# A change to a kernel

A Trainium2 kernel in raw Bass. Each change is traced through the code before it is run; then its result is given, and at the end why.

## The inputs

From the reference program:

~~~python
D_MODEL = 1024
BATCH = 1
SEQ = 256
DEPTH = 2
HEAD_DIM = 64
SWA_Q_HEADS = 8
SWA_KV_HEADS = 2
SWA_WINDOW = 128
SWA_BLOCK = 128
MOBA_HEADS = 8
MOBA_BLOCK = 256
MOBA_TOPK = 3
MOBA_Q_CHUNK = 128
GLA_HEADS = 4
GLA_DK = 64
GLA_DV = 128
GLA_GATE_RANK = 16
GLA_GATE_TEMP = 16.0
GLA_CHUNK = 64
N_BRANCH = 3
SWA_OUT_W = SWA_Q_HEADS * HEAD_DIM
MOBA_OUT_W = MOBA_HEADS * HEAD_DIM
GLA_OUT_W = GLA_HEADS * GLA_DV
D_FF = 2816
N_EXPERTS = 8
TOP_K = 2
D_FF_EXPERT = 1408
RMS_EPS = 1e-6
N_DENSE = (DEPTH + 1) // 2
N_MOE = DEPTH // 2
IN_WIDTHS = (SWA_Q_HEADS * HEAD_DIM, SWA_KV_HEADS * HEAD_DIM, SWA_KV_HEADS * HEAD_DIM,
             MOBA_HEADS * HEAD_DIM, MOBA_HEADS * HEAD_DIM, MOBA_HEADS * HEAD_DIM,
             GLA_HEADS * GLA_DK, GLA_HEADS * GLA_DK, GLA_HEADS * GLA_DV, GLA_HEADS * GLA_DV,
             GLA_GATE_RANK, N_BRANCH * D_MODEL)
IN_TOTAL = sum(IN_WIDTHS)
kernel_name = 'hybrid_swa_moba_gla_moe_block'
_drawn_inputs = setup_inputs
def setup_inputs(seed: int = 0) -> dict:
    key = jax.random.key(seed)
    ks = jax.random.split(key, 20)
    f32 = jnp.float32
    def nrm(k, shape, scale):
        return jax.random.normal(k, shape, f32) * scale
    def gain(k, shape):
        return 1.0 + 0.02 * jax.random.normal(k, shape, f32)
    return {
        'x': nrm(ks[0], (BATCH, SEQ, D_MODEL), 1.0),
        'norm1_g': gain(ks[1], (DEPTH, D_MODEL)),
        'w_in': nrm(ks[2], (DEPTH, D_MODEL, IN_TOTAL), D_MODEL ** -0.5),
        'swa_sinks': nrm(ks[3], (DEPTH, SWA_Q_HEADS), 0.5),
        'gla_w_gate': nrm(ks[4], (DEPTH, GLA_GATE_RANK, GLA_HEADS * GLA_DK), GLA_GATE_RANK ** -0.5),
        'gla_b_gate': nrm(ks[5], (DEPTH, GLA_HEADS * GLA_DK), 0.1),
        'gla_norm_g': gain(ks[6], (DEPTH, GLA_OUT_W)),
        'w_branch_a': nrm(ks[7], (DEPTH, SWA_OUT_W, D_MODEL), SWA_OUT_W ** -0.5),
        'w_branch_b': nrm(ks[8], (DEPTH, MOBA_OUT_W, D_MODEL), MOBA_OUT_W ** -0.5),
        'w_branch_c': nrm(ks[9], (DEPTH, GLA_OUT_W, D_MODEL), GLA_OUT_W ** -0.5),
        'w_o': nrm(ks[10], (DEPTH, D_MODEL, D_MODEL), D_MODEL ** -0.5),
        'norm2_g': gain(ks[11], (DEPTH, D_MODEL)),
        'ffn_w_gate': nrm(ks[12], (N_DENSE, D_MODEL, D_FF), D_MODEL ** -0.5),
        'ffn_w_up': nrm(ks[13], (N_DENSE, D_MODEL, D_FF), D_MODEL ** -0.5),
        'ffn_w_down': nrm(ks[14], (N_DENSE, D_FF, D_MODEL), D_FF ** -0.5),
        'moe_router': nrm(ks[15], (N_MOE, D_MODEL, N_EXPERTS), D_MODEL ** -0.5),
        'moe_w_gate': nrm(ks[16], (N_MOE, N_EXPERTS, D_MODEL, D_FF_EXPERT), D_MODEL ** -0.5),
        'moe_w_up': nrm(ks[17], (N_MOE, N_EXPERTS, D_MODEL, D_FF_EXPERT), D_MODEL ** -0.5),
        'moe_w_down': nrm(ks[18], (N_MOE, N_EXPERTS, D_FF_EXPERT, D_MODEL), D_FF_EXPERT ** -0.5),
        'final_norm_g': gain(ks[19], (D_MODEL,)),
    }
def setup_inputs(seed=0):
    import zlib
    import numpy as np
    out = dict(_drawn_inputs(seed))
    spreads = {}
    factors = {}
    for name, (base, spread) in spreads.items():
        noise = np.random.default_rng([zlib.crc32(name.encode()), seed]).standard_normal(out[name].shape)
        drawn = base * np.exp(spread * noise) if base else spread * noise
        out[name] = jnp.asarray(drawn.astype(out[name].dtype))
    for name, factor in factors.items():
        out[name] = (out[name] * factor).astype(out[name].dtype)
    return out
~~~

## The kernel

This version passes the check below. Parts that the changes do not touch are left out, as marked.

~~~python
from contextlib import ExitStack
import concourse.bass as bass
from concourse import mybir
F32 = mybir.dt.float32
F32R = mybir.dt.float32r
U32 = mybir.dt.uint32
I32 = mybir.dt.int32
ALU = mybir.AluOpType
ACT = mybir.ActivationFunctionType
AX = mybir.AxisListType
P = 128
T, D, LAYERS = 256, 1024, 2
TT = T // P
KD = D // P
# ... lines 15 to 18 left out
F, FE, NE = 2816, 1408, 8
# ... lines 20 to 37 left out
GATE_BLOCKS = [(0, 2), (2, 3), (5, 3), (8, 3), (11, 3), (14, 3), (17, 3), (20, 2), (22, 2)]
# ... lines 39 to 50 left out
FT, FET = F // P, FE // P
DK = 3
HALF = D // 2
QUARTER = D // 4
# ... lines 55 to 62 left out
def mixer_steps(l):
# ... lines 64 to 68 left out
    return out + [("wo" if l else "wof", s) for s in range(3)]
def dense_steps():
    return [(n, c) for c in range(NF) for n in ("gate", "up")] + [("down", j) for j in range(len(DOWN))]
# ... lines 72 to 75 left out
BEHIND = {("C0", 0): 0, ("branch", 7): 0, ("branch", 8): 0, ("wof", 2): 1, ("down", DOWN_END[0]): 0, ("down", DOWN_END[1]): 0}
STEPS = {l: mixer_steps(l) + ([("norm2", 0)] + dense_steps() if l == 0 else [("xT", 0)]) for l in range(LAYERS)}
def sizes(step):
# ... lines 79 to 95 left out
    if name in ("wo", "wof", "gate", "up"):
        return 2, ((FCOLS if name in ("gate", "up") else OCOLS)[i][1] // P + 1) // 2, 0, 0
    assert name == "down"
    return 1, 4 if i == 0 else 0, 0, 0
FIRST = {}
# ... lines 101 to 107 left out
NORM_PIECES = [[], [], [], OCOLS, [(0, HALF), (HALF, HALF)]]
# ... lines 109 to 111 left out
def squares_before(m):
    return sum(TT * len(pieces) for pieces in NORM_PIECES[:m])
# ... lines 114 to 124 left out
Y_BANKS = 2 * sum((w // P + 1) // 2 for _, w in OCOLS)
def y_banks(l, s):
    return Y_BANKS * l + Y_BANKS // 2 + sum((w // P + 1) // 2 for _, w in OCOLS[:s + 1])
def branch_banks(l, i):
    return Y_BANKS * l + sum((OCOLS[j % 3][1] // P + 1) // 2 for j in range(3, i + 1))
RING, LEAD = 5, 3
CAP = 4 * SW
BANKS = 4
HEAVY, LIGHT = 96, 64
OV = HEAVY - LIGHT
SLOTS = HEAVY + LIGHT
# ... lines 136 to 138 left out
HALF_E = FE // 2
SLAB = HALF_E // 2
OV_SLAB = 384
OV_CUTS = (((0, 384, 0), (384, 320, 0)), ((0, 320, 64), (320, 384, 0)))
TURNED = 5
STATIC = NE // 2 - 2
KQ = KD // 2
DQ = (FET + 1) // 2
E_UNITS = []
for _h in range(2):
    for _q in range(KQ):
        E_UNITS += [(which, e, 2 * _q, 2, HALF_E * _h, HALF_E) for which in ("gate", "up") for e in range(2)]
for _k in range(FET):
    E_UNITS += [("down", e, _k, 1, 0, D) for e in range(2)]
CHUNK = 8 * 2 * HALF_E
assert CHUNK == FET * D
CHUNK_AT = (CHUNK, 2 * CHUNK, 0)
def e_place(u):
    turn, at = (0, u) if u < 24 else (1, u - 24)
    if turn == 0 or at < 8:
        chunk, j, size = at // 8, at % 8, 2 * HALF_E
    else:
        chunk, j, size = 1 + (at - 8) // FET, (at - 8) % FET, D
    if chunk == 2:
        return CHUNK_AT[2] + CHUNK - size * (j + 1), size
    return CHUNK_AT[chunk] + size * j, size
def e_before(u):
    a, n = e_place(u)
# ... lines 167 to 175 stand in the diff
for _l in range(LAYERS):
    for _s in STEPS[_l]:
        _u, _b, _, _ = sizes(_s)
        for _n in range(_b):
            _end = FIRST[_l, _s][0] + _u - 1 if _s[0] != "down" else FIRST[_l, ("down", DOWN_END[_n // 2])][0]
            LAST_UNIT[FIRST[_l, _s][1] + _n] = _end
def dense_blocks():
    out = []
    for l in range(LAYERS):
        for name, i in STEPS[l]:
# ... lines 186 to 190 left out
            elif name in ("wo", "wof"):
# ... lines 192 to 194 left out
            elif name == "down":
                out.append(("ffn_w_down", l // 2) + GROUPS[DOWN[i][0]] + (HALF * DOWN[i][1], HALF))
    return out
def expert_blocks():
    return [(which, k0, k, c0, c) for which, e, k0, k, c0, c in E_UNITS if e == 0]
def starts(blocks):
    at, out = 0, {}
    for b in blocks:
        out[b] = at
        at += P * b[-3] * b[-1]
    return out
def build(nc, t):
    with ExitStack() as ctx:
        scope = [ctx]
        def sb(name, shape, dt=F32):
            return scope[0].enter_context(nc.sbuf_tensor(name, [P] + shape, dt))
        def sem(name):
            return ctx.enter_context(nc.semaphore(name))
        x = sb("x", [TT, D])
        def under(make):
            outer, scope[0] = scope[0], ExitStack()
            made = make()
            scope[0].close()
            scope[0] = outer
            return made
# ... lines 220 to 223 left out
            scope[0] = outer
            return a, sb(name_b, shape, F32R)
        def expert_buffers():
            squared, rows = in_one_place("squared", "rows", [3, CAP])
            return {
                "squared": squared, "rows": rows,
                "xe": sb("xe", [KD, SLOTS]),
# ... lines 231 to 236 stand in the diff
                "lg": sb("lg", [TT, NE]), "oh1": sb("oh1", [TT, NE]), "oh2": sb("oh2", [TT, NE]), "place": sb("place", [TT, NE]),
                "picked": sb("picked", [TT, NE], F32R), "ti": sb("ti", [8, TT]),
                "eslot": sb("eslot", [TT, NE]), "ecomb": sb("ecomb", [TT, NE]), "pcomb": sb("pcomb", [TT, POSITIONS]),
                "want": sb("want", [NE - 2]), "cmp": sb("cmp", [NE - 2, NE - 2]), "cmp2": sb("cmp2", [TT, NE - 2, NE - 2]),
                "one": sb("one", [8, NE]), "ids_f": sb("ids_f", [POSITIONS + 2]),
                "xl": sb("xl", [2, TT, LISTED]),
            }
        eb = under(expert_buffers)
# ... lines 245 to 249 left out
        sinks = sb("sinks", [LAYERS * SWA_H])
        router, r_gain = sb("router", [KD, NE]), sb("r_gain", [KD + 3, NE])
        least = sb("least", [NE, NE])
        nrm = sb("nrm", [8, TT])
        gn = sb("gn", [8, 2 * GH])
        g_row = sb("g_row", [D])
        pslots, pscale = sb("pslots", [TT, POSITIONS + 2]), sb("pscale", [TT, POSITIONS + 2, 4], F32R)
# ... lines 257 to 263 stand in the diff
        normg = sb("normg", [BW])
        tri16 = sb("tri16", [P])
        sb("tri16_end", [P])
        tri1, ones = sb("tri1", [P], F32R), sb("ones", [P], F32R)
        xhat = sb("xhat", [TT, D])
        hT_hi, hT_lo = sb("hT_hi", [KD, T], F32R), sb("hT_lo", [KD, T], F32R)
        start = ExitStack()
# ... lines 271 to 309 left out
        squared, rows = eb["squared"], eb["rows"]
        xe, sel, selT = eb["xe"], eb["sel"], eb["selT"]
        ehid, ehid2, ehT, ehT2 = eb["ehid"], eb["ehid2"], eb["ehT"], eb["ehT2"]
        y_hi, y_lo, y2 = eb["y_hi"], eb["y_lo"], eb["y2"]
        sg_e, sg2_e = eb["sg"], eb["sg2"]
        lg, oh1, oh2, place, picked, ti = (eb[n] for n in ("lg", "oh1", "oh2", "place", "picked", "ti"))
        eslot, ecomb, pcomb, want, cmp, cmp2 = (eb[n] for n in ("eslot", "ecomb", "pcomb", "want", "cmp", "cmp2"))
        one, ids_f, xl = (eb[n] for n in ("one", "ids_f", "xl"))
# ... lines 318 to 321 left out
        out_rows = final[:, 0:TT * D].rearrange("p (a b) -> p a b", a=TT)
        x_gain = final[:, TT * D:TT * D + TT * HALF].rearrange("p (a b) -> p a b", a=TT)
# ... lines 324 to 327 left out
        ps = ctx.enter_context(nc.psum_tensor("ps", [P, 2 * BANKS, 512], F32))
        s_x = [sem(f"s_x{h}") for h in range(3)]
        s_first, first_hi, first_lo = sem("s_first"), sem("first_hi"), sem("first_lo")
        in_hi, in_lo, sq_done, sq_folded = sem("in_hi"), sem("in_lo"), sem("sq_done"), sem("sq_folded")
        rstd_ready, diag_ready = sem("rstd_ready"), sem("diag_ready")
        silu_done, prod_done, prod_hi, prod_lo = sem("silu_done"), sem("prod_done"), sem("prod_hi"), sem("prod_lo")
        s_gain, s_small = sem("s_gain"), sem("s_small")
        s_normg = sem("s_normg")
        normg_used = sem("normg_used")
        s_grow = sem("s_grow")
        loaded = [sem(f"loaded{i}") for i in range(RING)]
        loaded_e = [sem(f"loaded_e{i}") for i in range(len(E_UNITS) // 2)]
        hi_done, lo_done, w_used = sem("hi_done"), sem("lo_done"), sem("w_used")
        ident_ready, consts, aT_zero, wg_zero = sem("ident_ready"), sem("consts"), sem("aT_zero"), sem("wg_zero")
        pool_seq = sem("pool_seq")
        aux_done = sem("aux_done")
        proj_free = [sem(f"proj_free{i}") for i in range(BANKS)]
        aux_free = [sem(f"aux_free{i}") for i in range(BANKS)]
        part_hi = sem("part_hi")
        dseq, aseq = sem("dseq"), sem("aseq")
        sq_sum, mean_sq, root = sem("sq_sum"), sem("mean_sq"), sem("root")
        z_ln, b_ready, b_exp, gla_qk = sem("z_ln"), sem("b_ready"), sem("b_exp"), sem("gla_qk")
        gn_sum, gn_mean, gn_root, oc_ready = sem("gn_sum"), sem("gn_mean"), sem("gn_root"), sem("oc_ready")
        state_ready = sem("state_ready")
        q_max, q_exp, q_prob = sem("q_max"), sem("q_exp"), sem("q_prob")
        y_ready, y_hi_done, y_lo_done, gates_done = sem("y_ready"), sem("y_hi_done"), sem("y_lo_done"), sem("gates_done")
        router_ready, picked_ready, diff_ready, e_ready = (
            sem("router_ready"), sem("picked_ready"), sem("diff_ready"), sem("e_ready"))
# ... lines 356 to 361 stand in the diff
        hid_filled, sg_ready, hid_ready = sem("hid_filled"), sem("sg_ready"), sem("hid_ready")
        turn0_read, turn1_read = sem("turn0_read"), sem("turn1_read")
        y_filled, y_hi_ready, y_split = sem("y_filled"), sem("y_hi_ready"), sem("y_split")
        added_filled, added = sem("added_filled"), sem("added")
        x_gain_ready, row_scale_ready = sem("x_gain_ready"), sem("row_scale_ready")
        out_ready, out_ready_a, s_out = sem("out_ready"), sem("out_ready_a"), sem("s_out")
        block = ctx.enter_context(nc.Block())
        def slot(n, part, size):
            return {"raw": raw, "hi": w_hi, "lo": w_lo}[part][:, (n - UNITS0) % RING, 0:size]
        def unit(n, part, k, w):
            return slot(n, part, k * w).rearrange("p (k c) -> p k c", k=k)
        def load_of(n):
# ... lines 374 to 383 stand in the diff
        def aux_bank(n):
            return ps[:, BANKS + n % BANKS, :]
        def projected(eng, n):
            eng.wait_ge(w_used, LAST_UNIT[n] + 1)
        def aux_filled(eng, n):
            eng.wait_ge(aux_done, n + 1)
        def proj_read(eng, n):
# ... lines 391 to 393 left out
        def slab_read(eng, l, name):
            first = FIRST[l, (name, 0)][1]
            for b in range(len(SLABS[name][2])):
                proj_read(eng, first + b)
# ... lines 398 to 404 left out
        def block_of(row, at, k, c):
            return row[at:at + P * k * c].rearrange("(p k c) -> p k c", p=P, k=k)
# ... lines 407 to 411 left out
        def _(sp):
            src0, _, w0 = static_units[0]
            sp.dma_start(unit(0, "raw", 4, w0)[:, 0:2, :], src0[:, 0:2, :]).then_inc(s_first, 16)
            for q, (k0, k1) in enumerate(((0, 2), (2, 4), (4, 8))):
                if q == 2:
                    sp.dma_start(unit(0, "raw", 4, w0)[:, 2:4, :], src0[:, 2:4, :]).then_inc(load_of(0)[0], 16)
                sp.dma_start(xf[:, k0:k1, :], t["x"][:, k0:k1, :]).then_inc(s_x[q], 16)
            def load(n, src, k, w):
                if n >= RING:
                    sp.wait_ge(w_used, n - RING + 1)
                sp.dma_start(unit(n, "raw", k, w), src).then_inc(load_of(n)[0], 16)
            def expert_load(u, experts, first=False):
                which, e, k0, k, c0, c = E_UNITS[u]
                src = block_of(t["experts"][experts[e]], expert_at[which, k0, k, c0, c], k, c)
                sp.dma_start(e_unit(u, first), src).then_inc(loaded_e[u // 2], 16)
            free_later = {name: units for units, name in E_FREE_LATER}
            early_at = FIRST[1, ("branch", 4)][0]
            for n, (src, k, w) in enumerate(static_units):
                if n == early_at:
                    sp.wait_ge(aux_done, FIRST[1, ("V3", 0)][2] + 2)
                if early_at <= n < early_at + len(free_later["v"]):
                    expert_load(free_later["v"][n - early_at], (0, 1))
                for u, step, kh, branch in E_STAGED:
                    if n == FIRST[1, step][0] + kh:
                        sp.wait_ge(y_ready, branch_banks(1, branch))
                        expert_load(u, (0, 1))
                if n:
                    load(n, src, k, w)
                if n == RING - 1:
                    sp.wait_ge(wg_zero, 1)
                    sp.dma_start(wg[0:GRANK, :, :], t["gla_w_gate"].rearrange("l r c -> r l c")).then_inc(s_small, 16)
                    sp.dma_start(wg[GRANK:GRANK + 1, :, :], t["gla_b_gate"].unsqueeze(0)).then_inc(s_small, 16)
                    sp.dma_start(sinks[:, :], t["swa_sinks"].rearrange("l h -> (l h)").partition_broadcast(P)).then_inc(s_small, 16)
                    sp.dma_start(router[:, :, :], t["router"]).then_inc(s_small, 16)
                    sp.dma_start(normg[:, :], t["gla_norm_g"][0].partition_broadcast(P)).then_inc(s_normg, 16)
                if n == FIRST[1, ("C4", 0)][0] + 1:
                    sp.wait_ge(normg_used, 1)
                    sp.dma_start(normg[:, :], t["gla_norm_g"][1].partition_broadcast(P)).then_inc(s_normg, 16)
            sp.wait_ge(y_ready, 2 * Y_BANKS)
# ... lines 451 to 471 stand in the diff
                    sp.wait_ge(e_used, i * E_GROUPS + at)
                    expert_load(u, experts)
            for tt in range(TT):
                sp.wait_ge(out_ready, tt + 1)
                sp.dma_start(t["out"][0, tt * P:(tt + 1) * P, HALF:D], out_rows[:, tt, HALF:D]).then_inc(s_out, 16)
            sp.wait_ge(s_out, 16 * 2 * TT)
        @block.gpsimd
        def _(pool):
# ... lines 480 to 514 left out
            pool.memset(r_gain[:, KD:KD + 3, :], 0.0)
            pool.tensor_tensor(r_gain[:, 0:KD, :], router[:, :, :],
                               gain[:, 3 * KD:4 * KD].unsqueeze(2).broadcast_to([P, KD, NE]), ALU.mult).then_inc(router_ready, 1)
            pool.wait_ge(w_used, FIRST[1, ("norm", 0)][0])
            pool.memset(buf["cg"][:, :, :], 1.0)
            pool.memset(aT[:, :, :, :], 0.0).then_inc(aT_zero, 1)
            pool.memset(pslots[:, :, :], 0.0)
# ... lines 522 to 531 stand in the diff
                pool.tensor_tensor(x_gain[:, tt, :], x[:, tt, 0:HALF], g_row[:, 0:HALF], ALU.mult).then_inc(x_gain_ready, 1)
        @block.scalar
        def _(act):
            seq = [0]
            def link(ins):
                seq[0] += 1
                ins.then_inc(aseq, 1)
# ... lines 539 to 552 left out
            def exponentials(l, quad):
                act.wait_ge(q_max, 4 * l + quad + 1)
                sm = xhat[:, :, :].rearrange("p a b -> p (a b)")
                for h in range(4):
                    for tt in range(TT):
                        at, w = 3 * P * h + P * tt, P * (tt + 1)
                        ins = act.activation(sm[:, at:at + w], sm[:, at:at + w], ACT.Exp,
# ... lines 560 to 569 left out
            def y_high(l, s):
                k0, k1 = OCOLS[s][0] // P, sum(OCOLS[s]) // P
# ... lines 572 to 593 left out
            def slab_added(eng, s):
                first = FIRST[1, ("wo", s)][1]
                for b, _, _ in bank_blocks(first, OCOLS[s][1] // P):
                    proj_read(eng, b)
            act.dma_start(gain[:, :], t["gain"]).then_inc(s_gain, 16)
            for l in range(LAYERS):
                if l:
                    act.dma_start(g_row[:, :], t["final_norm_g"].partition_broadcast(P)).then_inc(s_grow, 16)
                for step in STEPS[l]:
                    name, i = step
                    n, p, a, _ = FIRST[l, step]
                    if name in ("wo", "wof") and i == 0:
# ... lines 606 to 610 left out
                    if (name, i) in (("kdT", 0), ("wof", 1), ("wo", 1), ("down", DOWN_END[0] - 1)):
# ... lines 612 to 640 left out
                    elif name == "wof":
                        for b, _, _ in bank_blocks(p, OCOLS[i][1] // P):
                            proj_read(act, b)
                        k0, k1 = OCOLS[i][0] // P, sum(OCOLS[i]) // P
                        input_hi(1, k0, k1)
                        input_squares(k0, k1)
                    elif name == "down" and i in DOWN_END.values():
                        h = DOWN[i][1]
                        d = FIRST[0, ("down", 0)][1] + 2 * h
# ... lines 650 to 667 left out
                    elif name in SLABS:
                        if name in ("G6", "G7", "G8"):
                            g = int(name[1]) - 1
                            first = 0 if name == "G6" else GATE_BLOCKS[g][0]
                            slab_read(act, l, f"G{g}")
                            some = gates[:, first:sum(GATE_BLOCKS[g]), :]
                            act.activation(some, some, ACT.Sigmoid).then_inc(gates_done, 1)
                        for b, bank in enumerate(SLABS[name][2]):
# ... lines 676 to 679 left out
                            for c, w, dst, at in PIECES[name]:
                                func = ACT.Silu if dst == "cr" else ACT.Copy
                                ins = act.activation(buf[dst][:, tt, at:at + w], proj_bank(p + b)[:, c:c + w], func,
# ... lines 683 to 688 left out
                    elif step == ("branch", 0):
                        slab_read(act, l, "G8")
                        some = gates[:, GATE_BLOCKS[8][0]:sum(GATE_BLOCKS[8]), :]
# ... lines 692 to 727 left out
                    elif name == "wo" and i:
# ... lines 729 to 746 left out
            def gathered(i):
                for g in range(3):
                    act.wait_ge(xe_filled, i * 3 + g + 1)
                    for k in range(3 * g, min(3 * g + 3, KD)):
                        at = (k - 3 * g) * SLOTS
                        ins = act.activation(xe[:, k, :], ps[:, 2 + g, at:at + SLOTS], ACT.Copy,
# ... lines 753 to 758 left out
            last = act.value_load(ids[0:1, POSITIONS + 1:POSITIONS + 2], min_val=NE // 2 - 1, max_val=POSITIONS // 2 - 1)
            def gated(i):
                act.wait_ge(scale_ready, i + 1)
                for half in range(2):
                    for s in range(2):
                        act.wait_ge(hid_filled, i * 4 + 2 * half + s + 1)
                        act.activation(sg_e[:, s, :], ps[:, 2 * s, 0:SLAB], ACT.Silu, scale=slot_scale[:, 1:2]).then_inc(sg_ready, 1)
                    act.wait_ge(e_used, i * E_GROUPS + KQ * (half + 1))
                    act.activation(sg2_e[2 * OV:4 * OV, :], ps[0:2 * OV, 4, 0:OV_SLAB], ACT.Silu,
                                   scale=slot_scale[0:2 * OV, 3:4]).then_inc(sg_ready, 1)
            def weighted(h):
                act.activation(y_hi[:, h * HALF:(h + 1) * HALF], ps[:, 5 + h, :], ACT.Copy,
                               scale=slot_scale[:, 0:1]).then_inc(y_hi_ready, 1)
            def weighted_over():
                for h in range(2):
                    for q in range(2):
                        rows = slice(OV * (2 * h + q), OV * (2 * h + q + 1))
                        ins = act.activation(y2[rows, h, q * QUARTER:(q + 1) * QUARTER], ps[rows, 7, 0:QUARTER], ACT.Copy,
                                             scale=slot_scale[rows, 2:3])
                    ins.then_inc(y_hi_ready, 1)
            def full_pass(i):
                gated(i)
                for h in range(2):
                    act.wait_ge(y_filled, i * 2 + h + 1)
                    weighted(h)
# ... lines 784 to 789 stand in the diff
                full_pass(i)
            gated(last)
            sqrt_table()
            act.wait_ge(y_filled, last * 2 + 1)
            weighted_over()
            act.wait_ge(y_filled, last * 2 + 2)
            weighted(0)
            act.wait_ge(y_filled, last * 2 + 3)
            act.activation(ehid[:, 0:HALF], ps[:, 6, :], ACT.Copy, scale=slot_scale[:, 0:1]).then_inc(y_hi_ready, 1)
# ... lines 799 to 804 left out
            for tt in range(TT):
                act.wait_ge(x_gain_ready, tt + 1)
                act.activation(out_rows[:, tt, 0:HALF], x_gain[:, tt, :], ACT.Copy, scale=nrm[:, 4, tt:tt + 1]).then_inc(out_ready_a, 1)
            for tt in range(TT):
                act.wait_ge(out_ready_a, tt + 1)
                act.dma_start(t["out"][0, tt * P:(tt + 1) * P, 0:HALF], out_rows[:, tt, 0:HALF]).then_inc(s_out, 16)
        @block.vector
        def _(dve):
# ... lines 813 to 866 left out
            def token_scale(m, a):
                aux_filled(dve, a)
                dve.tensor_scalar(nrm[:, 3, :], aux_bank(a)[:, 0:TT], 1.0 / D, EPS, ALU.mult, ALU.add).then_inc(mean_sq, 1)
# ... lines 870 to 881 left out
            def y_rest(l, s):
                k0, k1 = OCOLS[s][0] // P, sum(OCOLS[s]) // P
                dve.wait_ge(y_hi_done, 3 * l + s + 1)
                dve.tensor_tensor(hT_lo[:, k0:k1, :], xT[:, k0:k1, :], hT_hi[:, k0:k1, :].bitcast(F32), ALU.subtract).then_inc(y_lo_done, 1)
            def product_lo(c):
                c0, w = FCOLS[c]
                dve.wait_ge(prod_hi, c + 1)
                cols = slice(c0 // P, (c0 + w) // P)
                dve.tensor_tensor(hidT_lo[:, cols, :], hu[:, 0:w // P, :], hidT_hi[:, cols, :].bitcast(F32),
# ... lines 891 to 897 left out
            def mean_square(m):
# ... lines 899 to 903 left out
                dve.tensor_scalar(nrm[:, 3, :], nrm[:, 3 if pieces > 1 else 0, :], 1.0 / D, EPS, ALU.mult, ALU.add).then_inc(mean_sq, 1)
            for l in range(LAYERS):
                for step in STEPS[l]:
# ... lines 907 to 953 left out
                    elif name in SLABS:
                        for b, bank in enumerate(SLABS[name][2]):
                            if bank[0] == "t":
                                continue
                            _, _, blocks, dst, at = bank
                            projected(dve, p + b)
                            rows = GRANK if bank[0] == "g" else P
                            dve.tensor_tensor(buf[dst][0:rows, at:at + blocks, :], bank_of(p + b, blocks)[0:rows],
# ... lines 962 to 1075 left out
                    elif name == "wo":
# ... lines 1077 to 1079 left out
                        for b, j, blocks in bank_blocks(p, k1 - k0):
                            projected(dve, b)
                            cols = slice(k0 + j, k0 + j + blocks)
                            dve.tensor_tensor(xT[:, cols, :], bank_of(b, blocks), xf[:, cols, :], ALU.add).then_inc(proj_free[b % BANKS], 1)
                    elif name == "xT":
                        rows_lo(1, 1)
                    elif name == "wof":
                        k0, k1 = OCOLS[i][0] // P, sum(OCOLS[i]) // P
                        for b, j, blocks in bank_blocks(p, k1 - k0):
                            projected(dve, b)
                            cols = slice(k0 + j, k0 + j + blocks)
                            dve.tensor_tensor(xf[:, cols, :], bank_of(b, blocks), xf[:, cols, :], ALU.add).then_inc(proj_free[b % BANKS], 1)
# ... lines 1092 to 1108 left out
                    elif name == "down":
                        if i == 0:
                            product_lo(NF - 1)
                        if i in DOWN_END.values():
                            h = DOWN[i][1]
                            d = FIRST[0, ("down", 0)][1] + 2 * h
                            for g in range(2):
                                projected(dve, d + g)
                                cols = slice(4 * h + 2 * g, 4 * h + 2 * g + 2)
                                dve.tensor_tensor(xf[:, cols, :], bank_of(d + g, 2), xf[:, cols, :], ALU.add).then_inc(proj_free[(d + g) % BANKS], 1)
# ... lines 1119 to 1140 left out
            dve.tensor_scalar(picked[:, :, :], place[:, :, :], 1.5, None, ALU.is_lt).then_inc(picked_ready, 1)
            for tt in range(TT):
                rows_lo(2, tt)
            def select(slot):
# ... lines 1145 to 1147 left out
                dve.tensor_tensor(sel[:, :, P:2 * P].rearrange("p t (g c) -> p t g c", g=4),
                                  iota[:, LIGHT + 1:HEAVY + 1].unsqueeze(1).unsqueeze(1).broadcast_to([P, TT, 4, OV]),
                                  slot(0, 1).unsqueeze(3).broadcast_to([P, TT, 4, OV]), ALU.is_equal).then_inc(sel_ready, 1)
# ... lines 1151 to 1182 left out
            dve.tensor_copy(ids[:, POSITIONS:POSITIONS + 2], ids_f[:, POSITIONS:POSITIONS + 2]).then_inc(iters_ready, 1)
# ... lines 1184 to 1195 left out
            dve.tensor_copy(ids[:, 2:POSITIONS], ids_f[:, 2:POSITIONS]).then_inc(route_ready, 1)
# ... lines 1197 to 1239 left out
            def add_rows(i):
                for g in range(4):
# ... lines 1242 to 1244 left out
                    dve.tensor_tensor(xs_, ps[:, 5 + g % 3, :], xs_, ALU.add).then_inc(added, 1)
# ... lines 1246 to 1292 left out
            def turned1(i):
                dve.wait_ge(hid_ready, i * 6 + 6)
                turn_main(TURNED, FET).then_inc(turn1_read, 1)
# ... lines 1296 to 1298 left out
            def rest(h):
                cols = slice(h * HALF, (h + 1) * HALF)
                dve.scalar_tensor_tensor(out=y_lo[:, cols], in0=ps[:, 5 + h, :], scalar=slot_scale[:, 0:1],
                                         in1=y_hi[:, cols].bitcast(F32), op0=ALU.mult, op1=ALU.subtract).then_inc(y_split, 1)
            def rest_over(h):
                for q in range(2):
                    rows, other = (slice(OV * (2 * g + q), OV * (2 * g + q + 1)) for g in (h, 1 - h))
                    cols = slice(q * QUARTER, (q + 1) * QUARTER)
# ... lines 1307 to 1341 left out
            for h in range(2):
                for tt in range(TT):
                    dve.wait_ge(added_filled, last * 4 + 4 + 2 * h + tt + 1)
                    xs_ = x[:, tt, h * HALF:(h + 1) * HALF]
                    dve.tensor_tensor(xs_, ps[:, LAST_BANKS[h][tt], :], xs_, ALU.add).then_inc(x_sum, 1)
# ... lines 1347 to 1350 left out
            for tt in range(TT):
                dve.scalar_tensor_tensor(out=out_rows[:, tt, HALF:D], in0=x[:, tt, HALF:D], scalar=nrm[:, 4, tt:tt + 1],
                                         in1=g_row[:, HALF:D], op0=ALU.mult, op1=ALU.mult).then_inc(out_ready, 1)
        @block.tensor
        def _(pe):
# ... lines 1356 to 1371 left out
            def plain(out, lhsT, rhs, start=True, stop=True):
                return pe.matmul(out, lhsT, rhs, start=start, stop=stop, skip_group_check=True)
# ... lines 1374 to 1376 left out
            def slab_added(s):
                first = FIRST[1, ("wo", s)][1]
                for b, _, _ in bank_blocks(first, OCOLS[s][1] // P):
                    proj_read(pe, b)
            def token_rows(s):
                c0, w = OCOLS[s]
                slab_added(s)
                for tt in range(TT):
# ... lines 1385 to 1387 left out
                    at = tt * w if s == 2 else 0
# ... lines 1389 to 1404 left out
            def spread_scale(m, a):
# ... lines 1406 to 1409 left out
                plain(aux_bank(a + 1)[:, 0:T], ones[:, :].bitcast(F32), diag).then_inc(aux_done, 1)
            for l in range(LAYERS):
                for step in STEPS[l]:
# ... lines 1413 to 1529 left out
                    elif name[0] == "S":
# ... lines 1531 to 1537 left out
                        for hh in range(4):
# ... lines 1539 to 1546 left out
                            plain(aux_bank(a + hh)[:, P:3 * P], q[:, P:T], k).then_inc(aux_done, 1)
                    elif name[0] == "P":
                        pe.wait_ge(q_prob, 4 * l + int(name[1]) + 1)
                        for hh in range(4):
                            aux_take(a + hh)
                            for blk in range(3):
                                at = (3 * hh + blk) * P
                                sm = xhat[:, :, :].rearrange("p a b -> p (a b)")
                                ins = pe.transpose(aux_bank(a + hh)[:, blk * P:(blk + 1) * P], sm[:, at:at + P], ident[:, :])
                            ins.then_inc(aux_done, 1)
                    elif name[0] == "V":
# ... lines 1558 to 1565 left out
                        for g in range(2):
                            aux_take(a + g)
                            for tt in range(TT):
                                for hh in (2 * g, 2 * g + 1):
# ... lines 1570 to 1572 left out
                                    for d in range(0, DH, 32):
                                        rows = slice(64 * (hh % 2) + d, 64 * (hh % 2) + d + 32)
                                        ins = plain(aux_bank(a + g)[rows, tt * P:T], v[:, d:d + 32], keys, start=tt == 0, stop=tt == 1)
                            ins.then_inc(aux_done, 1)
                    elif name == "branch":
# ... lines 1578 to 1585 left out
                        for k in range(4):
                            for blk in range(blocks):
                                if k == 0 and blk % 2 == 0:
                                    proj_take(p + blk // 2)
                                cols = slice(blk * P, (blk + 1) * P)
                                ins = feature_major(proj_bank(p + blk // 2)[:, (blk % 2) * T:(blk % 2 + 1) * T], oT_hi[:, b, k, :],
                                                    oT_lo[:, b, k, :], wh[:, k, cols], wl[:, k, cols], k == 0 and blk % 2 == 0, k == 3)
# ... lines 1593 to 1599 left out
                    elif name in ("wo", "wof", "gate", "up"):
                        blocks = (FCOLS if name in ("gate", "up") else OCOLS)[i][1] // P
                        hi, lo = (h2_hi, h2_lo) if name in ("gate", "up") else (hT_hi, hT_lo)
                        for kh in range(2):
                            unit_ready(n + kh)
                            wh, wl = unit(n + kh, "hi", 4, blocks * P), unit(n + kh, "lo", 4, blocks * P)
                            for kk in range(4):
# ... lines 1607 to 1609 left out
                                if step in (("wo", 0), ("wof", 0)):
                                    y_part(l, k)
                                for b in range(blocks):
                                    if k == 0 and b % 2 == 0:
                                        proj_take(p + b // 2)
                                    cols = slice(b * P, (b + 1) * P)
                                    ins = feature_major(proj_bank(p + b // 2)[:, (b % 2) * T:(b % 2 + 1) * T], hi[:, k, :], lo[:, k, :],
                                                        wh[:, kk, cols], wl[:, kk, cols], k == 0 and b % 2 == 0, k == KD - 1)
                                if kk == 3:
                                    ins.then_inc(w_used, 1)
                                if name == "wo" and i and k == 3:
# ... lines 1621 to 1625 left out
                    elif name == "down":
                        d = FIRST[l, ("down", 0)][1]
# ... lines 1628 to 1630 left out
                        wh, wl = unit(n, "hi", kn, HALF), unit(n, "lo", kn, HALF)
                        for kk in range(kn):
                            k = k0 + kk
                            for b in range(4):
# ... lines 1635 to 1637 left out
                                cols = slice(b * P, (b + 1) * P)
                                ins = feature_major(proj_bank(q)[:, (b % 2) * T:(b % 2 + 1) * T], hidT_hi[:, k, :], hidT_lo[:, k, :],
                                                    wh[:, kk, cols], wl[:, kk, cols], k == 0 and b % 2 == 0, k == FT - 1)
                        ins.then_inc(w_used, 1)
            a = ROUTER_AUX
            def logits(ks):
                for k in ks:
                    g = k % 4
                    ins = plain(aux_bank(a)[g * OV:(g + 1) * OV, 0:T], r_gain[:, k:k + 4, :].rearrange("p a b -> p (a b)"), xT[:, k, :],
                                start=k < 4, stop=k >= 4)
                return ins
            def keep_hot(bank, n, w):
                for _ in range(n):
                    plain(bank[:, 0:w], ident[:, :], e_unit(0)[:, 0, 0:w])
            idle = proj_bank(FIRST[1, ("wo", 1)][1])
# ... lines 1653 to 1668 left out
            plain(bank[:, 0:NE], tri1[:, :], picked[:, 0, :])
            plain(bank[:, NE:2 * NE], tri1[:, :], picked[:, 1, :], stop=False)
            plain(bank[:, NE:2 * NE], ones[:, :], picked[:, 0, :], start=False)
            plain(bank[:, 2 * NE:3 * NE], ones[:, :], picked[:, 0, :], stop=False)
            plain(bank[:, 2 * NE:3 * NE], ones[:, :], picked[:, 1, :], start=False).then_inc(aux_done, 1)
            keep_hot(idle, 2, 256)
            def gather(first=False):
                for g in range(3):
                    if first:
                        pe.wait_ge(h_lo_ready, TT * (g + 1))
                    if first and g == 2:
                        aux_read(pe, ROUTER_AUX + 1)
                    for k in range(3 * g, min(3 * g + 3, KD)):
                        out = ps[:, 2 + g, (k - 3 * g) * SLOTS:(k - 3 * g + 1) * SLOTS]
                        for n in range(4):
                            part, tt = n // 2, n % 2
                            ins = plain(out, row_part(part, g, tt)[:, (k - 3 * g) * P:(k - 3 * g + 1) * P], sel[:, tt, 0:SLOTS], start=n == 0, stop=n == 3)
                    ins.then_inc(xe_filled, 1)
            def scatter(g, bank=None):
                tt, h = g // 2, g % 2
                out, tokens, cols = ps[:, 5 + g % 3 if bank is None else bank, :], slice(tt * P, (tt + 1) * P), slice(h * HALF, (h + 1) * HALF)
                plain(out, selT[:, 0, tokens], y_hi[:, cols], stop=False)
                plain(out, selT[:, 0, tokens], y_lo[:, cols], start=False, stop=False)
                plain(out, selT[:, 1, tokens], y2[:, h, :], start=False).then_inc(added_filled, 1)
            def expert_ready(u, i):
                pe.wait_ge(loaded_e[u // 2], i * 32 + 32)
            def quads(bank, w, lhsT, rhs, first, last, order=range(4)):
                for g in order:
                    ins = plain(ps[g * OV:(g + 1) * OV, bank, 0:w], lhsT[:, g * OV:(g + 1) * OV], rhs[g // 2], first, last)
                return ins
            def hidden(half, q, i, first=False):
                u = (half * KQ + q) * 4
                units = [e_unit(u + n, first) for n in range(4)]
                ks = (2 * q, 2 * q + 1)
                for s in range(2):
                    cols = slice(s * SLAB, (s + 1) * SLAB)
# ... lines 1705 to 1708 left out
                    for kind in range(2):
                        if s == 0:
                            expert_ready(u + 2 * kind, i)
                        for kk, k in enumerate(ks):
                            ins = quads(2 * s + kind, SLAB, xe[:, k, 0:P], [units[2 * kind + e][:, kk, cols] for e in range(2)],
                                        k == 0, k == KD - 1, (0, 2, 1, 3) if half else (1, 3, 0, 2))
                    if q == KQ - 1:
# ... lines 1716 to 1720 left out
                for kk, k in enumerate(ks):
                    for w, s in sorted((OV_CUTS[half][s][1], s) for s in range(2)):
                        c0, _, at = OV_CUTS[half][s]
                        for kind in range(2):
                            g = 2 * kind + s
                            ins = plain(ps[g * OV:(g + 1) * OV, 4, at:at + w], xe[:, k, P:SLOTS],
                                        units[2 * kind][:, kk, c0:c0 + w], k == 0, k == KD - 1)
                ins.then_inc(e_used, 1)
            def slot_scales(i):
                pe.wait_ge(added, i * 4 + 2)
                for part, n in ((0, 2), (1, 1)):
                    for tt in range(TT):
# ... lines 1733 to 1765 stand in the diff
                    for g in range(3):
                        scatter(g)
                    pe.wait_ge(added, i * 4 + 1)
                    scatter(3)
                    slot_scales(i)
                hidden(0, 0, i)
                hidden(0, 1, i)
                hidden(0, 2, i)
                if first:
# ... lines 1775 to 1777 left out
            def second_half(i, first=False):
                for q in range(KQ):
                    hidden(1, q, i, first)
                pe.wait_ge(scale_ready, i + 1)
                pe.wait_ge(added, i * 4 + 4)
                pe.wait_ge(turn0_read, i * 3 + 3)
            pe.wait_ge(sel_ready, 1)
            gather(first=True)
            pe.wait_ge(moe_zero, 1)
            def full_pass(i, first=False):
# ... lines 1788 to 1794 stand in the diff
                full_pass(i, i == 0)
            pe.wait_ge(iters_ready, 1)
            last = pe.value_load(ids[0:1, POSITIONS + 1:POSITIONS + 2], min_val=NE // 2 - 1, max_val=POSITIONS // 2 - 1)
            with pe.Fori(STATIC, last) as i:
                full_pass(i)
            first_half(last)
            second_half(last)
            for q in range(DQ - 1):
                down(q, last)
            k = FET - 1
            down_ready(k, last)
            down_over([k]).then_inc(y_filled, 1)
            for h in range(2):
                down_main(k, h)
            def last_rows(h, tt):
                return ps[:, LAST_BANKS[h][tt], :], slice(tt * P, (tt + 1) * P)
            pe.wait_ge(y_split, last * 3 + 4)
            for h in range(2):
                for tt in range(TT):
                    out, tokens = last_rows(h, tt)
                    plain(out, selT[:, 1, tokens], y2[:, h, :], stop=False)
            pe.wait_ge(y_hi_ready, last * 4 + 3)
            for tt in range(TT):
                out, tokens = last_rows(0, tt)
                plain(out, selT[:, 0, tokens], y_hi[:, 0:HALF], start=False, stop=False)
            pe.wait_ge(y_split, last * 3 + 5)
            for tt in range(TT):
                out, tokens = last_rows(0, tt)
                plain(out, selT[:, 0, tokens], y_lo[:, 0:HALF], start=False).then_inc(added_filled, 1)
            pe.wait_ge(y_hi_ready, last * 4 + 4)
            for tt in range(TT):
                out, tokens = last_rows(1, tt)
                plain(out, selT[:, 0, tokens].bitcast(F32), ehid[:, 0:HALF], start=False).then_inc(added_filled, 1)
# ... lines 1828 to 1830 left out
def kernel(**inputs):
# ... lines 1832 to 1845 left out
    laid["experts"] = np.stack([np.concatenate([cut(given["moe_w_" + w][0, e], *block) for w, *block in expert_blocks()]) for e in range(NE)])
    laid["router"] = given["moe_router"][0].reshape(KD, P, NE).transpose(1, 0, 2)
# ... lines 1848 to 1854 left out
    tensors["out"] = nc.dram_tensor("out_0", (1, T, D), F32, kind="ExternalOutput").ap()
# ... lines 1856 to 1858 left out
~~~

## The check

Each version is built for the chip and then run in the instruction-level simulator with its race detector on. The run must end, and the outputs must be finite and agree with the reference within bounds. A version can fail by a data race, a semaphore race, a deadlock, NaN or inf, wrong values, a read of memory that it has not written, or a refusal by the build. The simulator fills memory that was never written with NaN and refuses most reads of bytes that still belong to an earlier tile.

## Change 1, to the kernel above

~~~diff
--- before.py
+++ after.py
@@ -167,9 +167,21 @@
     here = [v for v in range(len(E_UNITS)) if (v < 24) != (u < 24) and e_place(v)[0] < a + n and a < sum(e_place(v))]
     return max(here)
 E_STAGED = ((12, ("wo", 1), 0, 4), (13, ("wo", 1), 0, 4), (14, ("wo", 1), 1, 6))
-E_FREE_LATER = (((0, 1, 2, 3, 4, 5, 16, 17), "v"), ((6, 7, 8, 9, 10, 11, 15), "y"), ((18, 19), "wo"),
-                ((20, 21), "router"), ((22, 23), "counts"))
-AHEAD = (24, 25)
+E_FREE_LATER = (((0, 1, 2, 3, 4, 5, 16, 17, 23), "v"), ((6, 7, 8, 9, 10, 11, 15), "y"), ((18, 19), "wo"),
+                ((20, 21), "router"), ((22,), "counts"))
+AHEAD = (24, 25, 26, 27)
+def e_first_place(u):
+    if u < 24:
+        return e_place(u)
+    gate_up = 4 * 2 * KQ
+    if u < gate_up:
+        return e_place(u - len(AHEAD))
+    at, size = CHUNK_AT[0] + 2 * HALF_E * (gate_up - len(AHEAD) - 24) + D * (u - gate_up), D
+    return (at, size) if at + size <= CHUNK_AT[0] + CHUNK else e_place(u - len(AHEAD) * 2 * HALF_E // D)
+def e_first_before(u):
+    a, n = e_first_place(u) if u >= 24 else e_place(u)
+    others = range(24) if u >= 24 else [v for v in range(len(E_UNITS)) if v not in AHEAD]
+    return max(v for v in others if e_first_place(v)[0] < a + n and a < sum(e_first_place(v)))
 E_GROUP = [u // 4 for u in range(len(E_UNITS))]
 E_GROUPS = E_GROUP[-1] + 1
 LAST_UNIT = {}
@@ -231,6 +243,7 @@
                 "sel": sb("sel", [TT, 2 * P], F32R), "selT": sb("selT", [2, T], F32R),
                 "ehid": sb("ehid", [FE]), "ehid2": sb("ehid2", [OV_SLAB]),
                 "ehT": sb("ehT", [FET, P]), "ehT2": sb("ehT2", [FET, OV]),
+                "e_ahead2": under(lambda: sb("e_ahead2", [2 * 2 * HALF_E])),
                 "y_hi": sb("y_hi", [D], F32R), "y_lo": sb("y_lo", [D], F32R),
                 "y2": sb("y2", [2, HALF], F32R),
                 "sg": sb("sg_e", [2, SLAB]), "sg2": sb("sg2_e", [OV_SLAB]),
@@ -257,7 +270,7 @@
         ids = sb("ids", [POSITIONS + 2], I32)
         slot_scale, spare = sb("slot_scale", [4]), sb("spare", [16])
         qm, ql, qs = sb("qm", [4, 2]), sb("ql", [4, 2]), sb("qs", [4, 2])
-        e_ahead = sb("e_ahead", [len(AHEAD) * 2 * HALF_E])
+        e_ahead = sb("e_ahead", [2 * 2 * HALF_E])
         e_ring = under(lambda: sb("e_ring", [3 * CHUNK]))
         mask = sb("mask", [2, 3 * P])
         wg = sb("wg", [LAYERS, GH * GDK])
@@ -356,6 +369,7 @@
         h_hi_ready, h_lo_ready = sem("h_hi_ready"), sem("h_lo_ready")
         scale_known, scale_filled, scale_ready = sem("scale_known"), sem("scale_filled"), sem("scale_ready")
         route_ready = sem("route_ready")
+        y2_zero = sem("y2_zero")
         iters_ready, moe_zero, sel_ready, x_sum, x_rows = sem("iters_ready"), sem("moe_zero"), sem("sel_ready"), sem("x_sum"), sem("x_rows")
         e_used, xe_ready, xe_filled = sem("e_used"), sem("xe_ready"), sem("xe_filled")
         logits_done, logits_copied = sem("logits_done"), sem("logits_copied")
@@ -374,10 +388,11 @@
             return loaded[n % RING], 16 * (n // RING + 1)
         def e_unit(u, first=False):
             _, _, _, k, _, c = E_UNITS[u]
-            at, size = e_place(u)
+            at, size = e_first_place(u) if first else e_place(u)
             place = e_ring[:, at:at + size]
             if first and u in AHEAD:
-                place = e_ahead[:, AHEAD.index(u) * size:(AHEAD.index(u) + 1) * size]
+                n = AHEAD.index(u)
+                place = (e_ahead, eb["e_ahead2"])[n // 2][:, n % 2 * size:(n % 2 + 1) * size]
             return place.rearrange("p (k c) -> p k c", k=k)
         def proj_bank(n):
             return ps[:, n % BANKS, :]
@@ -451,21 +466,24 @@
             for u in free_later["y"]:
                 expert_load(u, (0, 1))
             sp.wait_ge(w_used, UNITS0)
-            for u in free_later["wo"]:
-                expert_load(u, (0, 1))
+            for u in free_later["wo"] + AHEAD:
+                expert_load(u, (0, 1), first=True)
             sp.wait_ge(aux_done, ROUTER_AUX + 1)
             for u in free_later["router"]:
                 expert_load(u, (0, 1))
             sp.wait_ge(aux_done, ROUTER_AUX + 2)
             for u in free_later["counts"]:
                 expert_load(u, (0, 1))
-            for u in range(24, len(E_UNITS)):
-                if u not in AHEAD:
-                    sp.wait_ge(e_used, E_GROUP[e_before(u)] + 1)
+            for u in range(24 + len(AHEAD), len(E_UNITS)):
+                sp.wait_ge(e_used, E_GROUP[e_first_before(u)] + 1)
                 expert_load(u, (0, 1), first=True)
             sp.wait_ge(route_ready, 1)
             iters = sp.value_load(ids[0:1, POSITIONS:POSITIONS + 1], min_val=NE // 2, max_val=POSITIONS // 2)
-            with sp.Fori(1, iters) as i:
+            experts = [sp.value_load(ids[0:1, 2 + e:3 + e], min_val=0, max_val=NE - 1) for e in range(2)]
+            for u in range(len(E_UNITS)):
+                sp.wait_ge(e_used, E_GROUP[e_first_before(u)] + 1 if u < 24 else E_GROUPS + E_GROUP[e_before(u)] + 1)
+                expert_load(u, experts)
+            with sp.Fori(2, iters) as i:
                 experts = [sp.value_load(ids[0:1, bass.ds(i * 2 + e, 1)], min_val=0, max_val=NE - 1) for e in range(2)]
                 for u in range(len(E_UNITS)):
                     at = E_GROUP[e_before(u)] + 1 - (E_GROUPS if u < 24 else 0)
@@ -522,10 +540,11 @@
             pool.memset(pscale[:, :, :, :].bitcast(F32), 0.0)
             pool.wait_ge(w_used, UNITS0)
             pool.memset(one[:, :, :], 0.0)
-            pool.memset(y2[:, :, :].bitcast(F32), 0.0)
             for at, r in enumerate(WANT):
                 ins = pool.memset(want[:, at:at + 1], float(r))
             ins.then_inc(moe_zero, 1)
+            pool.wait_ge(e_used, E_GROUP[AHEAD[-1]] + 1)
+            pool.memset(y2[:, :, :].bitcast(F32), 0.0).then_inc(y2_zero, 1)
             pool.wait_ge(s_grow, 16)
             for tt in range(TT):
                 pool.wait_ge(x_sum, tt + 1)
@@ -784,6 +803,7 @@
                 act.wait_ge(e_used, i * E_GROUPS + E_GROUPS)
                 weighted_over()
                 gathered(i + 1)
+            act.wait_ge(y2_zero, 1)
             for i in range(STATIC):
                 full_pass(i)
             with act.Fori(STATIC, last) as i:
@@ -1733,33 +1753,33 @@
                         ins = plain(ps[:, 6, 8 * part:8 * part + 4 * n], sel[:, tt, part * P:(part + 1) * P],
                                     pscale[:, tt, bass.ds(i * 2, n), :].rearrange("p a b -> p (a b)"), start=tt == 0, stop=tt == TT - 1)
                 ins.then_inc(scale_filled, 1)
-            def down_unit(k, e):
-                return e_unit(2 * KQ * 4 + 2 * k + e)[:, 0, :]
+            def down_unit(k, e, first=False):
+                return e_unit(2 * KQ * 4 + 2 * k + e, first)[:, 0, :]
             def down_ready(k, i):
                 expert_ready(2 * KQ * 4 + 2 * k, i)
-            def down_main(k, h):
+            def down_main(k, h, first=False):
                 cols = slice(h * HALF, (h + 1) * HALF)
-                ins = quads(5 + h, HALF, ehT[:, k, :], [down_unit(k, e)[:, cols] for e in range(2)], k == 0, k == FET - 1)
+                ins = quads(5 + h, HALF, ehT[:, k, :], [down_unit(k, e, first)[:, cols] for e in range(2)], k == 0, k == FET - 1)
                 if k == FET - 1:
                     ins.then_inc(y_filled, 1)
-            def down_over(ks):
+            def down_over(ks, first=False):
                 for k in ks:
                     for g in range(4):
-                        ins = plain(ps[g * OV:(g + 1) * OV, 7, 0:QUARTER], ehT2[:, k, :], down_unit(k, 0)[:, g * QUARTER:(g + 1) * QUARTER],
+                        ins = plain(ps[g * OV:(g + 1) * OV, 7, 0:QUARTER], ehT2[:, k, :], down_unit(k, 0, first)[:, g * QUARTER:(g + 1) * QUARTER],
                                     k == 0, k == FET - 1)
                 return ins
             def k_pair(q):
                 return range(2 * q, min(2 * q + 2, FET))
-            def down(q, i):
+            def down(q, i, first=False):
                 for k in k_pair(q):
                     down_ready(k, i)
                     if k == TURNED:
                         pe.wait_ge(turn1_read, i * 2 + 1)
                     for h in range(2):
-                        down_main(k, h)
+                        down_main(k, h, first=first)
                 if q == TURNED // 2:
                     pe.wait_ge(turn1_read, i * 2 + 2)
-                down_over(k_pair(q)).then_inc(e_used, 1)
+                down_over(k_pair(q), first).then_inc(e_used, 1)
             def first_half(i, first=False):
                 if not first:
                     pe.wait_ge(y_split, i * 3 + 3)
@@ -1788,7 +1808,7 @@
                 first_half(i, first)
                 second_half(i, first)
                 for q in range(DQ):
-                    down(q, i)
+                    down(q, i, first)
                 pe.wait_ge(sel_ready, i + 2)
                 gather()
             for i in range(STATIC):
~~~

### Trace

**1. The diff, hunk by hunk.**
- Unit 23 moves from "counts" to "v". AHEAD becomes (24, 25, 26, 27). `e_first_place` and `e_first_before` are new.
- `e_ahead2`, 2816 floats, is placed under the following `y_hi`, `y_lo` and `y2`.
- `e_ahead` stays at 2816 floats.
- Semaphore `y2_zero` is new.
- `e_unit` uses the first-trip places and splits AHEAD over two buffers.
- SP loads AHEAD after `w_used`, loads the rest of trip 0 by new waits, peels trip 1, and starts its Fori at 2.
- Pool moves the `y2` memset behind `e_used`, then increments `y2_zero`.
- ScalarE gets `act.wait_ge(y2_zero, 1)` before its passes.
- PE passes `first` to the down helpers.

**2. Places on trip 0.** HALF_E is 704, so a gate/up unit holds 1408 floats and a down unit 1024. There are 32 + 22 = 54 units, E_GROUPS is 14, and CHUNK is 11264.
- Units 28..31 go to `e_place(24..27)`, which is 11264 to 16896.
- Units 32..36 go to 16896 + 1024n, ending at 22016, inside the chunk end of 22528.
- Unit 37 on uses `e_place(u - 5)`. Units 37..47 fill 22528 to 33792, and units 48..53 descend from 11264 to 5120.

No two second-turn units overlap.

**3. Are trip 0 loads held until the old bytes are read?** Unit 28 covers unit 0, so the wait is `e_used >= 1`. Unit 36 (20992 to 22016) meets units 6 and 7, group 1, value 2. Unit 47 meets unit 15, value 4. Unit 53 (5120 to 6144) meets units 19 and 20, value 6. Groups 0 to 5 read only units 0..23, so these loads form no cycle of their own.

**4. Trip 1 on SP.** For u < 24, `others` includes u itself, so the wait is never below u's own group.
- Unit 0 shares bytes with unit 28: value 8.
- Unit 7 meets unit 36: value 10.
- Unit 15 meets unit 47: value 12.
- Unit 20 meets unit 53: value 14.
- Unit 21 meets no second-turn unit, so its own group gives 6.

Units from 24 wait at least 14 + 1, after all of trip 0. Each `loaded_e` pair therefore gets trip 1 increments only after PE has passed its wait for 32. Fori from 2 continues at trip 2. This part is ordered.

**5. Unit 23 loaded early.** It lies at floats 0 to 1408 of `e_ring`, over `mask` (768), `wg` (512) and the first 128 floats of `normg`. Is `normg` still needed? If a branch step takes one unit (its `sizes` line is left out), the load comes at `n == early_at + 8`, after `load(n - 1)` waited for `w_used >= early_at + 3`, and branches 4 to 6 are consumed by then. The step order is left out too, so nothing printed makes this a fault. Units 22 and 23 share `loaded_e[11]`, and PE waits for the full 32.

**6. Bytes of `e_ahead2`.** It covers `y_hi` (1024), `y_lo` (1024) and 768 floats of `y2`. PE reads units 26 and 27 in `hidden(1, 2, 0, first)`, group 6. Trip 0's `y_hi` is written after `act.wait_ge(y_filled, ...)`, hence after PE's down matmuls, which follow group 6. The old `y2` memset would have hit these bytes, and `pool.wait_ge(e_used, E_GROUP[AHEAD[-1]] + 1)` now holds it. E_GROUP[27] is 6, so Pool waits for 7. `moe_zero` still follows `one` and `want` and no longer depends on `y2`, so PE is free to enter `full_pass(0)`.

**7. Who raises `e_used` to 7?** Each `hidden(half, q)` ends with `ins.then_inc(e_used, 1)`. Half 0 gives 1, 2, 3, 4. `hidden(1, 0)` gives 5, `hidden(1, 1)` 6 and `hidden(1, 2)` 7. Pool's memset, and with it `y2_zero`, needs three quarters of half 1.

**8. What does half 1 need from ScalarE?** The matmuls of both halves write the same banks: `quads(2 * s + kind, SLAB, ...)` fills banks 0 to 3 with `k == 0` as start, and the overflow goes to bank 4 at `out = ps[g * OV:(g + 1) * OV, 4, at:at + w]`. ScalarE empties the half 0 gates in `gated(0)`: `act.activation(sg_e[:, s, :], ps[:, 2 * s, 0:SLAB], ACT.Silu, ...)` and the read of `ps[0:2 * OV, 4, 0:OV_SLAB]`. `hidden(1, 0)` restarts bank 0 from its first matmul, so PE must be held until that bank has been read.

The lines around that hold in `hidden` (1705 to 1708) are left out. The printed bank use requires one: the Trainium skill's PSUM page says a TensorE write and a ScalarE read of one bank and quadrant must be kept apart, and the unchanged kernel passes the race detector. The hold must rest on ScalarE's reads, directly or through VectorE's product, which needs `sg_ready`.

**9. Where does ScalarE stand then?** The new wait is at block level, directly before `for i in range(STATIC): full_pass(i)`. STATIC is 2, and `full_pass(0)` begins with `gated(i)`. Could `gated(0)` run before the wait? Its only printed calls are inside `full_pass` and at `last`, both later, and the skill lists ScalarE's queue as strict FIFO. So every half 0 SiLU of trip 0 comes after `y2_zero` reaches 1.

**10. The cycle by hand.** PE finishes `first_half(0)`: `e_used` is 4 and `hid_filled` is 2. It enters `hidden(1, 0)` and is held for banks 0 to 3. ScalarE, having copied `xe`, is at `y2_zero >= 1`. Pool is at `e_used >= 7`. VectorE waits for `sg_ready`, which ScalarE has not raised. SP can bring units up to those waiting on `e_used` of at most 4, and no load helps PE. `e_used` stays at 4. No other printed line increments `y2_zero`. The wait was needed only before `weighted_over()` writes `y2`, yet it stands in front of `gated(0)`.

**11. Remaining places.** The memset of `y2` through a float32 view is a legal Pool SBUF write. `down_unit(k, e, first)` takes trip 0's places; the peeled last pass keeps the default, which suits `last >= 3`. Any race of `y2` readers against the memset would come later than step 10.

**12. Weighing.** The addressing and the load waits hold on the printed lines. The cycle ScalarE → Pool → PE → ScalarE is met in trip 0 on every schedule. The one unseen link is PE's hold before half 1; without it the unchanged kernel would already race on banks 0 to 4. The forecast is a deadlock.

Verdict before the run: it deadlocks (chance of passing: 4 in 100).

### Result

The version deadlocked.

~~~text
DeadlockException: Deadlock detected!
simulate(): machine quiescent with 18 timeline(s) still parked — deadlock:
  core 0 I-10549: parked on SemWait { wait: SyncWait { sync_type: semaphore, id: 215, ant_name: Some("hid_ready"), wait_mode: sem_ge_imm, wait_value: Some(1), wait_reg: None }, receive_overhead_ns: 12 }
  core 0 I-1288: parked on SemWait { wait: SyncWait { sync_type: semaphore, id: 208, ant_name: Some("e_used"), wait_mode: sem_ge_imm, wait_value: Some(7), wait_reg: None }, receive_overhead_ns: 35 }
  core 0 I-2097: parked on SemWait { wait: SyncWait { sync_type: semaphore, id: 202, ant_name: Some("y2_zero"), wait_mode: sem_ge_imm, wait_value: Some(1), wait_reg: None }, receive_overhead_ns: 4 }
  core 0 I-3632: parked on SemWait { wait: SyncWait { sync_type: semaphore, id: 214, ant_name: Some("sg_ready"), wait_mode: sem_ge_imm, wait_value: Some(1), wait_reg: None }, receive_overhead_ns: 7 }
[cut]
~~~

## Trying a fix

Step 10 found it: `y2_zero` >= 1 is ScalarE's wait, `e_used` >= 7 is Pool's, `sg_ready` >= 1 is VectorE's, and `hid_ready` >= 1 is likely TensorE's hold. The wait belongs directly before `weighted_over()`, ScalarE's first write of `y2`.

~~~diff
--- before.py
+++ after.py
@@ -802,7 +802,7 @@
                     weighted(h)
                 act.wait_ge(e_used, i * E_GROUPS + E_GROUPS)
+                act.wait_ge(y2_zero, 1)
                 weighted_over()
                 gathered(i + 1)
-            act.wait_ge(y2_zero, 1)
             for i in range(STATIC):
                 full_pass(i)
~~~

`gated(0)` now runs first, so TensorE can reach `e_used` 7, Pool clears `y2`, and ScalarE finds `y2_zero` at 1. Later passes find it still at 1, so a constant wait inside `Fori` is harmless. No space is added. The risk is a second fault hidden so far: the early load of unit 23 over `normg`, or `e_ahead2` over older buffers whose last use is left out. Everything printed is ordered. Chance of passing: 74 in 100.

The patched version passed the check.

The run confirms that moving `act.wait_ge(y2_zero, 1)` ends the deadlock, and the check shows no second fault; the patched version was not run on a chip. The patch cures the fault and gives up no part of the change. The hunks for unit 23 and `e_ahead2` passed only together with the rest, so neither is proven alone. That `hid_ready` is TensorE's hold remains a guess at left-out lines, marked likely.

## Why change 1 failed

The deciding rule, from code and message, is that, in one engine's in-order stream, a wait must not precede work that the awaited increment depends on. Before the change there was no `y2_zero`: the memset stood before `moe_zero`, with no `e_used` wait, and PE waits for `moe_zero` before its first `full_pass`. A chip would hang too (not run): the Trainium skill's page on debugging hangs lists an unsatisfiable set of semaphore waits as a cause.

The trace in hindsight. The forecast was right. Steps 7, 9 and 10 decided it and hold. Step 8 inferred PE's hold before half 1 from the bank use, because the lines in `hidden` are left out; the parked wait for `hid_ready` fits it, though the message names no engine. Step 5 rested on an unseen `sizes` line and step order, so the early load of unit 23 was open; the patched version keeps that load and passes. Step 10's claim that PE had finished `first_half(0)` passes over left-out lines; the parked waits fit it. Step 12 calls PE's hold the one unseen link, which is too narrow: VectorE's wait for `sg_ready` and the increment of `hid_ready` stand in left-out lines too, and only the parked waits speak for them.

To carry over. When a memset is delayed behind a progress semaphore and announced by a new one, list what the engine taking the new wait must still do for that progress; the wait may stand anywhere after that work and before the first access it protects.
